# A change to a kernel

A Trainium2 kernel in raw Bass. Each change is traced through the code before it is run; then its result is given, and at the end why.

## The inputs

From the reference program:

~~~python
D_MODEL = 2048
BATCH = 1
SEQ = 256
DEPTH = 2
HEAD_DIM = 128
N_HEADS = D_MODEL // HEAD_DIM
H_DIFF = N_HEADS // 4
H_FOX = (N_HEADS - H_DIFF) // 2
H_DIL = N_HEADS - H_FOX - H_DIFF
DIFF_QK_DIM = HEAD_DIM // 2
DIFF_V_DIM = HEAD_DIM
DIL_PATTERNS = ((128, 1), (512, 4), (2048, 16))
Q_BLOCK = 128
NUM_BUCKETS = 32
MAX_DISTANCE = 2048
D_FF = 4 * D_MODEL
N_MOD = 6
RMS_EPS = 1e-6
FOX_QKV = 3 * H_FOX * HEAD_DIM
DIL_QKV = 3 * H_DIL * HEAD_DIM
DIFF_QK = 4 * H_DIFF * DIFF_QK_DIM
DIFF_V = H_DIFF * DIFF_V_DIM
P_IN = FOX_QKV + H_FOX + DIL_QKV + DIFF_QK + DIFF_V
SPLIT_IDX = [FOX_QKV, FOX_QKV + H_FOX, FOX_QKV + H_FOX + DIL_QKV, FOX_QKV + H_FOX + DIL_QKV + DIFF_QK]
kernel_name = "hybrid_fox_dilated_diff_adaln"
_drawn_inputs = setup_inputs
def setup_inputs(seed: int = 0) -> dict:
    key = jax.random.key(seed)
    ks = jax.random.split(key, 18)
    f32 = jnp.float32
    nrm = lambda k, shape, s: jax.random.normal(k, shape, f32) * s
    return {
        "x": nrm(ks[0], (BATCH, SEQ, D_MODEL), 1.0),
        "c": nrm(ks[1], (BATCH, D_MODEL), 1.0),
        "w_ada": nrm(ks[2], (DEPTH, D_MODEL, N_MOD * D_MODEL), 0.5 * D_MODEL ** -0.5),
        "b_ada": nrm(ks[3], (DEPTH, N_MOD * D_MODEL), 0.02),
        "norm1_g": 1.0 + nrm(ks[4], (DEPTH, D_MODEL), 0.05),
        "w_in": nrm(ks[5], (DEPTH, D_MODEL, P_IN), D_MODEL ** -0.5),
        "b_forget": 2.0 + nrm(ks[6], (DEPTH, H_FOX), 0.5),
        "lambda_q1": nrm(ks[7], (DEPTH, DIFF_QK_DIM), 0.1),
        "lambda_k1": nrm(ks[8], (DEPTH, DIFF_QK_DIM), 0.1),
        "lambda_q2": nrm(ks[9], (DEPTH, DIFF_QK_DIM), 0.1),
        "lambda_k2": nrm(ks[10], (DEPTH, DIFF_QK_DIM), 0.1),
        "diff_subln_g": 1.0 + nrm(ks[11], (DEPTH, DIFF_V_DIM), 0.05),
        "w_out": nrm(ks[12], (DEPTH, D_MODEL, D_MODEL), D_MODEL ** -0.5),
        "norm2_g": 1.0 + nrm(ks[13], (DEPTH, D_MODEL), 0.05),
        "w_mlp1": nrm(ks[14], (DEPTH, D_MODEL, D_FF), D_MODEL ** -0.5),
        "w_mlp2": nrm(ks[15], (DEPTH, D_FF, D_MODEL), D_FF ** -0.5),
        "rel_table": nrm(ks[16], (NUM_BUCKETS, H_DIL + H_DIFF), 0.5),
        "final_norm_g": 1.0 + nrm(ks[17], (D_MODEL,), 0.05),
    }
def setup_inputs(seed=0):
    import zlib
    import numpy as np
    out = dict(_drawn_inputs(seed))
    spreads = {}
    factors = {'lambda_q1': 3.587,
     'lambda_k1': 5.643,
     'lambda_q2': 8.0,
     'lambda_k2': 7.144,
     'diff_subln_g': 4.45}
    for name, (base, spread) in spreads.items():
        noise = np.random.default_rng([zlib.crc32(name.encode()), seed]).standard_normal(out[name].shape)
        drawn = base * np.exp(spread * noise) if base else spread * noise
        out[name] = __import__('jax').numpy.asarray(drawn.astype(out[name].dtype))
    for name, factor in factors.items():
        out[name] = (out[name] * factor).astype(out[name].dtype)
    return out
~~~

## The kernel

This version passes the check below. Parts that the changes do not touch are left out, as marked.

~~~python
from contextlib import ExitStack
import math
import numpy as np
import concourse.bass as bass
from concourse import mybir
F32 = mybir.dt.float32
F32R = mybir.dt.float32r
ALU = mybir.AluOpType
ACT = mybir.ActivationFunctionType
AX_X = mybir.AxisListType.X
P = 128
D = 2048
S = 256
DEPTH = 2
TB = S // P
KT = D // P
HD = 128
H_FOX, H_DIL, H_DIFF = 6, 6, 4
DQK = 64
# ... lines 20 to 23 left out
TOP = 3e38
NB = H_DIL + H_DIFF
NUM_BUCKETS, MAX_DISTANCE = 32, 2048
N = 512
CH = 8
RING = 4
GROUPS = 48
FF0 = 16
PART = 1024
PAIRS = 8
COL_FOX = 0
COL_F = 3 * H_FOX * HD
# ... lines 36 to 41 stand in the diff
TILES_11 = [1] * 6 + [0] * 2
TILES_OUT = [1] * 10 + [0] * 6 + [1] * 8 + [2] * 4 + [0] * 4
TILES_GATE2, TILES_NEXT = [1, 0, 1, 0] + [0] * 4, [1] * 4 + [0] * 4
START_TILES = 64
OWN_TILES = 128
PARTS = (START_TILES + OWN_TILES) // 16 * DEPTH
OUT_ORDER = ([(j, k) for j in (0, 1) for k in range(6)] + [(j, k) for j in (0, 1) for k in (6, 7)]
             + [(j, k) for j in (2, 3) for k in range(CH)])
# ... lines 50 to 75 left out
def trunk(nc, x, c, w_ada, b_ada, norm1_g, w_in, b_forget, lambda_q1, lambda_k1, lambda_q2, lambda_k2,
          diff_subln_g, w_out, norm2_g, w_mlp1, w_mlp2, rel_table, final_norm_g,
          hot, kinds, causal, tri, ident, flip, out):
    with ExitStack() as ctx:
# ... lines 80 to 84 left out
        x_res = sb("x_res", [P, TB, D])
        h_hi, h_lo = sb("h_hi", [P, KT, S], F32R), sb("h_lo", [P, KT, S], F32R)
# ... lines 87 to 104 left out
        ssq, ssum, msq, rstd = sb("ssq", [P, TB, 2]), sb("ssum", [P, TB]), sb("msq", [P, TB]), sb("rstd", [P, TB])
# ... lines 106 to 110 left out
        ps = ctx.enter_context(nc.psum_tensor("ps", [P, 8, 512], F32))
# ... lines 112 to 124 left out
        xn = area[:, 4096:6144].rearrange("p (b t n) -> p b t n", b=2, t=TB)
        h32 = area[:, 6144:7168].rearrange("p (b n) -> p b n", b=2)
# ... lines 127 to 144 left out
        mod_out = sem("mod_out")
# ... lines 146 to 150 left out
        stat_sum, stat_ms, stat_rstd = sem("stat_sum"), sem("stat_ms"), sem("stat_rstd")
        gsc_done = sem("gsc_done")
        xn_done = sem("xn_done")
        xt_done = sem("xt_done")
        h32_done, h_rounded, h_split = sem("h32_done"), sem("h_rounded"), sem("h_split")
# ... lines 156 to 171 left out
        bias_mm, dist_mm, dist_out, dist_saved, flipped_in, bias_out, lam_dot, lam_exp, lam_diff, lam_done = (sem(k) for k in (
# ... lines 173 to 179 left out
        def chunk_no(l, g):
            return CH * (GROUPS * l + g)
        W_IN_GROUPS, DVE_GROUPS, GATED_GROUPS = 12, 20, 12
# ... lines 183 to 186 left out
        def _(sp):
            def load_chunk(q, s, sources):
                sp.wait_ge(w_split, q + 1)
                for lo, width, src in sources:
                    sp.dma_start(w_raw[:, s, :, lo:lo + width], src).then_inc(w_landed[s], 32 // len(sources))
            def load_tile(layer, t, k, col):
# ... lines 193 to 205 stand in the diff
            sp.dma_start(rows_sb[48:80, :], norm2_g.rearrange("l (k p) -> (l k) p", p=P)).then_inc(s_rows, 16)
            sp.dma_start(ident_sb[:], ident).then_inc(s_rows, 16)
            for t in range(4):
                load_tile(0, t, t, 0)
# ... lines 210 to 215 left out
            for n, v in enumerate((lambda_q1, lambda_k1, lambda_q2, lambda_k2)):
                for l in range(DEPTH):
                    sp.dma_start(lam_sb[:, n, l, :], v[l:l + 1, :].to_broadcast([P, DQK])).then_inc(s_lam, 16)
            for l in range(DEPTH):
                sp.dma_start(sub_raw[:, l:l + 1], diff_subln_g[l].rearrange("(p a) -> p a", a=1)).then_inc(s_small, 16)
                for t in range(TB):
                    sp.dma_start(bf[:, l, t, :], b_forget[l:l + 1, :].to_broadcast([P, H_FOX])).then_inc(s_small, 16)
# ... lines 223 to 228 stand in the diff
                    sp.dma_start(scratch, by_dist).then_inc(dist_saved, 16)
                if t == 16:
                    sp.wait_ge(dist_saved, 16)
                    sp.dma_start(flipped, blocks).then_inc(flipped_in, 16)
            for l in range(DEPTH):
                wi = w_in[l].rearrange("(k p) n -> p k n", p=P)
# ... lines 235 to 265 stand in the diff
                    for n in range(sum(tiles_c[:s + 4]), sum(tiles_c[:s + 5])):
                        tile_c(n)
                for first in (0, 2):
                    counts = TILES_NEXT if first else TILES_GATE2
                    counts = [0] * 8 if first and l == DEPTH - 1 else counts
                    with sp.Fori(0, 2) as i:
                        def tile_e(n):
                            if first:
# ... lines 274 to 284 left out
            for n in range(4 * TB):
                t, j = n % TB, n // TB
                sp.wait_ge(y_final, n + 1)
                sp.dma_start(out[0, t * P:(t + 1) * P, N * j:N * j + N], x_res[:, t, N * j:N * j + N]).then_inc(s_out, 16)
            sp.wait_ge(s_out, 16 * 4 * TB)
        @block.gpsimd
        def _(pool):
            pool.sem_inc(w_split, RING)
            pool.sem_inc(w_used, RING)
# ... lines 294 to 300 left out
            def start_part(n, slot, free, layer, col):
# ... lines 302 to 305 left out
                pool.wait_ge(acc_zeroed, n + 1)
                pool.dma_start(ada_acc[0:1, slot, :], b_ada[layer:layer + 1, bass.ds(col, PART)]).then_inc(acc_bias[slot], 16)
            def inv_rms(n):
                pool.wait_ge(stat_ms, n + 1)
                pool.tensor_tensor(rstd[:], msq[:], half_neg[:, 0:TB], ALU.pow).then_inc(stat_rstd, 1)
            for n in range(4):
                start_part(n, n % 2, n - 1 if n >= 2 else None, 0, PART * n)
            for l in range(DEPTH):
                n0 = tiles0(l) // 16
                if l:
                    pool.wait_ge(f_logits, l)
                pool.dma_start(wf_raw[:], w_in[l][:, COL_F:COL_DIL].rearrange("(k p) n -> p k n", p=P)).then_inc(wf_landed, 16)
                start_part(n0, 0, n0 - 1, l, 2 * D)
                inv_rms(2 * l)
                with pool.Fori(0, 3) as i:
                    start_part(n0 + 1 + i, 1, n0 + 1 + i, l, 3 * D + PART * i)
                start_part(n0 + 4, 0, n0 + 3, l, 2 * D + PART)
                start_part(n0 + 5, 1, n0 + 4, l, 4 * D + PART)
                for a in range(2):
                    pool.wait_ge(yms_done, 2 * l + a + 1)
                    pool.tensor_tensor(yrs[:], yms[:], half_neg[:], ALU.pow).then_inc(yrs_done, 1)
                inv_rms(2 * l + 1)
                pool.wait_ge(h_split, 8 * (2 * l + 2))
                pool.memset(mlp_acc, 0.0).then_inc(acc_clear, 1)
                with pool.Fori(0, 2) as i:
                    start_part(n0 + 6 + i, 0, n0 + 6 + i, l, 5 * D + PART * i)
# ... lines 332 to 337 left out
        def _(act):
            def round_chunk(q, s, turn):
                act.wait_ge(w_landed[s], 32 * turn)
                act.wait_ge(w_used, q + 1)
                act.activation(w_hi[:, s], w_raw[:, s], ACT.Copy).then_inc(w_rounded, 1)
            def group(l, g, side, take_out, last=False):
                turn = 2 * GROUPS * l + 2 * g
                for n in range(4 if last else CH):
                    if n == 7:
                        take_out()
                    round_chunk(CH * GROUPS * l + CH * g + (n + 4), n % RING, turn + (2 + n // RING))
                    if n in side:
                        side[n]()
                if last:
                    take_out()
            def mod_column(n, dst):
                act.wait_ge(mod_summed, n + 1)
                act.activation(dst, ps[:, B_M, 0:8], ACT.Copy).then_inc(mod_out, 1)
            def mod_row(n, col):
                act.wait_ge(mod_summed, n + 1)
                act.activation(gate[:, bass.ds(col, N)], ps[:, B_Y, :], ACT.Copy)
                act.activation(gate[:, bass.ds(col + N, N)], ps[:, B_M, :], ACT.Copy).then_inc(mod_out, 1)
            def qkv_out(l, g, slot, bank):
                act.wait_ge(w_used, RING + CH * GROUPS * l + CH * g + CH)
                act.activation(qkv[:, slot, 0, :], ps[:, bank, :], ACT.Copy)
                act.activation(qkv[:, slot, 1, :], ps[:, bank + 1, :], ACT.Copy).then_inc(out_act, 1)
# ... lines 364 to 367 left out
            def exps(pair, maps):
                act.wait_ge(z_done, pair + 1)
                for m in range(maps):
                    for b in range(TB):
                        r = z[:, m, P * b:P + 2 * P * b]
                        last = act.activation(r, r, ACT.Exp, scale=-1.0, bias=low[:, 2 * m + b:2 * m + b + 1],
                                              accum_out=den[:, 2 * m + b:2 * m + b + 1])
                last.then_inc(exp_done, 1)
            def p_copy(pair):
                act.wait_ge(p_turned, pair + 1)
                act.activation(p_t[:, 0, :], ps[:, B_T, 0:384], ACT.Copy)
                act.activation(p_t[:, 1, :], ps[:, B_T + 1, 0:384], ACT.Copy).then_inc(p_copied, 1)
# ... lines 380 to 383 left out
            def y_squares(pair):
                act.wait_ge(y_done, pair + 1)
                for m in range(4):
                    last = act.activation(y32[:, m * P:(m + 1) * P], ps[:, B_Y, m * P:(m + 1) * P], ACT.Square,
                                          accum_out=yss[:, m:m + 1])
                last.then_inc(ysq_done, 1)
# ... lines 390 to 394 left out
            def squares_ahead(n, groups):
                act.wait_ge(out_dve, groups)
                for t in range(TB):
                    if t:
                        act.wait_ge(sq_done, 4 * n + 1)
                    act.activation(squares[0], x_res[:, t, 0:3 * N], ACT.Square, accum_out=ssq[:, t, 0:1]).then_inc(sq_done, 1)
            def squares_rest(n, firsts, groups):
                for t in range(TB):
# ... lines 403 to 407 left out
                    act.activation(squares[1], x_res[:, t, 3 * N:D], ACT.Square, accum_out=ssq[:, t, 1:2]).then_inc(sq_done, 1)
            def build_h(n):
                act.wait_ge(gsc_done, n + 1)
                for u in range(8):
                    act.wait_ge(xt_done, 8 * n + u + 1)
                    if u >= 2:
# ... lines 414 to 420 stand in the diff
                    act.activation(h_hi[:, 2 * u:2 * u + 2, :], h32[:, u % 2, :].rearrange("p (a n) -> p a n", a=2),
                                   ACT.Copy).then_inc(h_rounded, 1)
            act.wait_ge(rows_turned, 1)
            act.activation(cols[:], ps[:, B_T, 0:80], ACT.Copy).then_inc(cols_done, 1)
# ... lines 425 to 427 left out
            act.activation(by_dist, ps[0:NB, 0, 0:383], ACT.Copy).then_inc(dist_out, 1)
            for h in range(0, NB, 2):
                act.wait_ge(bias_mm, h // 2 + 1)
                act.activation(bias[:, h:h + 2, :], ps[:, h // 2 % 4, :].rearrange("p (a n) -> p a n", a=2), ACT.Copy)\
                   .then_inc(bias_out, 1)
            act.wait_ge(s_x, 32)
            act.wait_ge(fill_done, 1)
            for t in range(TB):
# ... lines 436 to 444 stand in the diff
                    squares_ahead(2 * l, DVE_GROUPS * l - 1)
                    squares_rest(2 * l, GATED_GROUPS * l, DVE_GROUPS * l)
                build_h(2 * l)
                def round_forget():
                    act.wait_ge(wf_landed, 16 * (l + 1))
                    act.activation(wf_hi[:], wf_raw[:], ACT.Copy).then_inc(wf_rounded, 1)
                def log_forget():
                    act.wait_ge(f_x, l + 1)
                    act.activation(fa[:], fx[:], ACT.Abs).then_inc(f_a, 1)
                    act.wait_ge(f_a, l + 1)
# ... lines 455 to 461 stand in the diff
                group(l, 1, {3: forget_copy, 5: lambda: mod_row(n0, 0)}, lambda: qkv_out(l, 1, 1, PAIR_T))
                with act.Fori(0, 3) as i:
                    def mixer(pair, k):
                        return {0: lambda: qk_copy(pair, HD ** -0.5), 1: lambda: exps(pair, 2),
                                3: lambda: p_copy(pair), 4: lambda: y_round(pair, k)}
                    group(l, 3 * i + 2, mixer(2 * i + pair0, 2 * i), lambda: qkv_out(l, 3 * i + 2, 2, PAIR_B))
                    group(l, 3 * i + 3, mixer(2 * i + (pair0 + 1), 2 * i + H_FOX), lambda: qkv_out(l, 3 * i + 3, 0, PAIR_A))
                    mods2 = mods[:, 1].rearrange("p a k -> p (a k)")
                    group(l, 3 * i + 4, {5: lambda: mod_column(i + (n0 + 1), mods2[:, bass.ds(8 * i, 8)])},
                          lambda: qkv_out(l, 3 * i + 4, 1, PAIR_T))
# ... lines 472 to 476 left out
                side = {0: lambda: qk_copy(pair, DQK ** -0.5), 2: lambda: exps(pair, 4), 5: lambda: p_copy(pair),
# ... lines 478 to 486 left out
                def quarter(first, i):
                    f = i + (4 * l + first)
                    for j in range(8):
                        def squared():
                            for b in range(2):
# ... lines 492 to 494 left out
                                act.activation(u32[:, b, :], ps[:, B_T + b, :], ACT.Square).then_inc(u32_done, 1)
# ... lines 496 to 499 left out
                        def relu():
                            act.wait_ge(w_used, 8 * CH * i + (RING + chunk_no(l, FF0) + 8 * CH * first + CH * (j + 1)))
                            bank = PAIR_A if j % 2 == 0 else PAIR_B
                            act.activation(u_tok[:, 0, :], ps[:, bank, :], ACT.Relu)
                            act.activation(u_tok[:, 1, :], ps[:, bank + 1, :], ACT.Relu).then_inc(relu_done, 1)
# ... lines 505 to 524 left out
        def _(dve):
            def split_chunk(q, s):
                dve.wait_ge(w_rounded, q + 1)
                dve.tensor_tensor(w_lo[:, s], w_raw[:, s], w_hi[:, s].bitcast(F32), ALU.subtract).then_inc(w_split, 1)
# ... lines 529 to 535 left out
            def group(l, g, counts, tile, side, take_out, last=False):
                for n in range(4 if last else CH):
                    if n == 7:
                        take_out()
                    split_chunk(CH * GROUPS * l + CH * g + (n + 4), n % RING)
                    for m in range(sum(counts[:n]), sum(counts[:n + 1])):
                        tile(m)
                    if n in side:
                        side[n]()
                if last:
                    take_out()
# ... lines 547 to 568 left out
            def diff_weights(l, pair, n):
# ... lines 570 to 572 left out
                dve.tensor_scalar(rlam[:], rden[:, 4:8], neglam[:, l:l + 1], None, ALU.mult).then_inc(rlam_done, 1)
                for m in range(2):
                    for b in range(TB):
                        r = z[:, m, P * b:P + 2 * P * b]
                        last = dve.tensor_scalar(r, r, rden[:, 2 * m + b:2 * m + b + 1], None, ALU.mult)
                last.then_inc(first_scaled, 1)
                dve.wait_ge(rlam_done, n + 1)
                dve.wait_ge(first_scaled, n + 1)
                for m in range(2):
                    for b in range(TB):
                        at = slice(P * b, P + 2 * P * b)
                        last = dve.scalar_tensor_tensor(out=z[:, m, at], in0=z[:, 2 + m, at],
                                                        scalar=rlam[:, 2 * m + b:2 * m + b + 1], in1=z[:, m, at],
                                                        op0=ALU.mult, op1=ALU.add)
                last.then_inc(p_done, 1)
            def y_split(pair, k):
                dve.wait_ge(y_hi, pair + 1)
                dve.tensor_tensor(u_lo[:, bass.ds(k, 2), :], ps[:, B_Y, :].rearrange("p (a n) -> p a n", a=2),
                                  u_hi[:, bass.ds(k, 2), :].bitcast(F32), ALU.subtract).then_inc(y_lo, 1)
            def y_norm(n):
                dve.wait_ge(ysq_done, n + 1)
                dve.tensor_scalar(yms[:], yss[:], 1.0 / HD, EPS, ALU.mult, ALU.add).then_inc(yms_done, 1)
                dve.wait_ge(yrs_done, n + 1)
                for m in range(4):
                    last = dve.tensor_scalar(y32[:, m * P:(m + 1) * P], ps[:, B_Y, m * P:(m + 1) * P], yrs[:, m:m + 1],
                                             None, ALU.mult)
                last.then_inc(yn_done, 1)
            def y_split_diff(pair, k):
                dve.wait_ge(y_hi, pair + 1)
                dve.tensor_tensor(u_lo[:, k:k + 2, :], y32.rearrange("p (a n) -> p a n", a=2),
                                  u_hi[:, k:k + 2, :].bitcast(F32), ALU.subtract).then_inc(y_lo, 1)
            def add_gated(d, gated_before, used, bank, col):
                dve.wait_ge(w_used, RING + used)
                if not (isinstance(d, int) and d == 0):
                    dve.wait_ge(out_dve, d)
                for t in range(TB):
                    dve.tensor_tensor(gated[:, t, :], ps[:, bank + t, :], gate[:, col:col + N], ALU.mult)\
                       .then_inc(gated_done, 1)
                for t in range(TB):
                    dve.wait_ge(gated_done, 2 * gated_before + t + 1)
                    dve.tensor_tensor(x_res[:, t, col:col + N], x_res[:, t, col:col + N], gated[:, t, :], ALU.add)\
                       .then_inc((x_first, out_dve)[t], 1)
            def norm_stats(n):
                dve.wait_ge(sq_done, 4 * n + 4)
# ... lines 617 to 649 stand in the diff
                    last = dve.tensor_tensor_reduce(lam_junk[:, 2 * a + l], lam_sb[:, 2 * a, l], lam_sb[:, 2 * a + 1, l],
                                                    1.0, 0.0, ALU.mult, ALU.add, lam_s[:, 2 * a + l:2 * a + l + 1])
            last.then_inc(lam_dot, 1)
            dve.wait_ge(lam_exp, 1)
            dve.tensor_tensor(lam_d[:], lam_e[:, 2:4], lam_e[:, 0:2], ALU.subtract).then_inc(lam_diff, 1)
            dve.wait_ge(lam_diff, 1)
            dve.wait_ge(s_small, 16 * 3 * DEPTH)
            for l in range(DEPTH):
                dve.tensor_scalar(neglam[:, l:l + 1], lam_d[:, l:l + 1], -lam_init(l), None, ALU.add)
                dve.tensor_scalar(sub_col[:, l:l + 1], sub_raw[:, l:l + 1], 1.0 - lam_init(l), None, ALU.mult)\
                   .then_inc(lam_done, 1)
            dve.wait_ge(cols_done, 1)
# ... lines 662 to 674 stand in the diff
                def forget_logits():
                    dve.wait_ge(f_logits, l + 1)
                    dve.tensor_tensor(fx[:], ps[:, B_M, 0:TB * H_FOX].rearrange("p (t h) -> p t h", t=TB), bf[:, l], ALU.add)\
                       .then_inc(f_x, 1)
                    dve.wait_ge(f_x, l + 1)
                    dve.tensor_scalar(fm[:], fx[:], 0.0, None, ALU.min).then_inc(f_min, 1)
                def forget_logs():
                    dve.wait_ge(f_min, l + 1)
                    dve.wait_ge(f_l, l + 1)
                    dve.tensor_tensor(lf[:], fm[:], fl[:], ALU.subtract).then_inc(f_log, 1)
                tile_a = lambda m: sum_tile(t0, m, 0, in0 + 1)
                group(l, 0, TILES_0, tile_a, {0: split_forget, 7: lambda: (forget_logits(), forget_logs())}, nothing)
                group(l, 1, TILES_1, lambda m: tile_a(8 + m), {}, nothing)
                with dve.Fori(0, 3) as i:
                    def tile_b(first):
                        return lambda m: sum_tile(16 * i + (t0 + 16), first + m, 1, i + (in1 + 1))
                    def own_rows():
                        dve.wait_ge(f_copied, l + 1)
                        for a in range(2):
                            last = dve.tensor_scalar(f_one[0:H_FOX, a, :], f_row[0:H_FOX, :],
                                                     ident_sb[0:H_FOX, bass.ds(2 * i + a, 1)], None, ALU.mult)
                        last.then_inc(f_masked, 1)
                    def take_bias():
                        dve.tensor_copy(pair_bias, bias[:, bass.ds(2 * i, 2), :]).then_inc(bias_taken, 1)
# ... lines 699 to 707 left out
                def tile_c(m):
# ... lines 709 to 777 left out
                for t in range(TB):
                    dve.wait_ge(acc_gated, TB * l + t + 1)
                    dve.tensor_tensor(x_res[:, t, :], x_res[:, t, :], mlp_acc[:, t, :], ALU.add).then_inc(acc_added, 1)
# ... lines 781 to 789 left out
            dve.wait_ge(stat_rstd, 2 * DEPTH + 1)
            for n in range(4 * TB):
                t, j = n % TB, n // TB
                dve.scalar_tensor_tensor(out=x_res[:, t, N * j:N * j + N], in0=x_res[:, t, N * j:N * j + N],
                                         scalar=rstd[:, t:t + 1], in1=final_g[:, N * j:N * j + N],
                                         op0=ALU.mult, op1=ALU.mult).then_inc(y_final, 1)
        @block.tensor
        def _(pe):
            def multiply(q, s, k, hi, lo, bank, first, last):
                pe.wait_ge(w_split, RING + q + 1)
                for a in range(2):
                    for t in range(TB):
# ... lines 802 to 805 left out
                        mm = pe.matmul(o, x_hi, w_lo[:, s, a, :], start=False, stop=last and a == 1)
                mm.then_inc(w_used, 1)
            def group(q, hi, lo, bank, side={}, ahead={}):
                for c in range(CH):
                    if c in ahead:
                        ahead[c]()
                    multiply(q + c, c % RING, c, hi, lo, bank, c == 0, c == CH - 1)
                    if c in side:
                        side[c]()
            def sum_columns(n, slot):
                pe.wait_ge(a_done, 16 * n + 20)
                if not (isinstance(n, int) and n == 0):
                    pe.wait_ge(mod_out, n)
                for m in range(8):
                    mm = pe.matmul(ps[:, B_M, m:m + 1], ada_acc[:, slot, m * P:(m + 1) * P], ones[:, 0:1], start=True, stop=True)
                mm.then_inc(mod_summed, 1)
            def sum_rows(n, slot):
                pe.wait_ge(a_done, 16 * n + 20)
# ... lines 824 to 848 stand in the diff
                    for a in range(2):
                        for t in range(TB):
                            mm = pe.transpose(ps[:, B_T + b, a * S + t * P:a * S + (t + 1) * P],
                                              qkv[:, slot, t, col + a * HD:col + (a + 1) * HD], ident_sb[:])
                mm.then_inc(qk_turned, 1)
            def score(pair, kind, parts, fox_pairs=None):
                pe.wait_ge(qk_copied, pair + 1)
                pe.wait_ge(y_lo, pair + 1)
                pe.wait_ge(mod_out, parts)
                if kind == "fox":
                    pe.wait_ge(f_masked, fox_pairs)
                for a in range(2):
                    for b in range(TB):
                        keys = P * (b + 1)
                        o = ps[:, B_Y + a, P * b:P * b + keys]
                        mm = pe.matmul(o, q_t[:, a * S + b * P:a * S + (b + 1) * P], k_t[:, a * S:a * S + keys],
                                       start=True, stop=kind != "fox")
                        if kind == "fox":
                            pe.matmul(o, f_one[0:H_FOX, a, b * P:(b + 1) * P], ones[0:H_FOX, 0:keys], start=False, stop=False)
                            mm = pe.matmul(o, minus[:, :], f_one[0:H_FOX, a, 0:keys], start=False, stop=True)
                mm.then_inc(scored, 1)
            def score_diff(pair, parts):
                pe.wait_ge(qk_copied, pair + 1)
                pe.wait_ge(y_lo, pair + 1)
                pe.wait_ge(mod_out, parts)
                for a in range(2):
                    for m in range(2):
                        r = slice(DQK * m, DQK * (m + 1))
                        for b in range(TB):
                            keys = P * (b + 1)
                            mm = pe.matmul(ps[:, B_T + 2 * a + m, P * b:P * b + keys],
                                           q_t[r, a * S + b * P:a * S + (b + 1) * P], k_t[r, a * S:a * S + keys],
                                           start=True, stop=True)
                mm.then_inc(scored, 1)
            def turn_p(pair):
                pe.wait_ge(p_done, pair + 1)
                for a in range(2):
                    for n in range(3):
                        mm = pe.transpose(ps[:, B_T + a, n * P:(n + 1) * P], z[:, a, n * P:(n + 1) * P], ident_sb[:])
                mm.then_inc(p_turned, 1)
            def mix(pair, slot, col):
                pe.wait_ge(p_copied, pair + 1)
                for a in range(2):
                    v = [qkv[:, slot, t, col + a * HD:col + (a + 1) * HD] for t in range(TB)]
                    pe.matmul(ps[:, B_Y, a * S:(a + 1) * S], v[0], p_t[:, a, 0:S], start=True, stop=False)
                    mm = pe.matmul(ps[:, B_Y, a * S + P:(a + 1) * S], v[1], p_t[:, a, S:384], start=False, stop=True)
                mm.then_inc(y_done, 1)
            def mix_diff(pair, slot, col):
                pe.wait_ge(p_copied, pair + 1)
                for a in range(2):
# ... lines 899 to 902 left out
                    mm = pe.matmul(o[1], p_t[:, a, 2 * P:3 * P], v[1], start=False, stop=True)
                mm.then_inc(y_done, 1)
            def turn_y(n):
                pe.wait_ge(yn_done, n + 1)
                for m in range(4):
                    mm = pe.transpose(ps[:, B_M, m * P:(m + 1) * P], y32[:, m * P:(m + 1) * P], ident_sb[:])
                mm.then_inc(yn_turned, 1)
            pe.wait_ge(s_rows, 64)
            pe.transpose(ps[:, B_T, 0:80], rows_sb, ident_sb[0:80, 0:80]).then_inc(rows_turned, 1)
            pe.wait_ge(s_const, 96)
            pe.matmul(ps[0:NB, 0, 0:383], table_sb, hot_sb, start=True, stop=True).then_inc(dist_mm, 1)
            pe.wait_ge(flipped_in, 16)
            for h in range(0, NB, 2):
                if h // 2 >= 4:
                    pe.wait_ge(bias_out, h // 2 - 3)
# ... lines 918 to 928 stand in the diff
                    for k in range(KT):
                        x_hi, x_lo = (v[:, k, t * P:(t + 1) * P] for v in (h_hi, h_lo))
                        o = ps[:, B_M, t * H_FOX:(t + 1) * H_FOX]
                        pe.matmul(o, x_hi, wf_hi[:, k, :], start=k == 0, stop=False)
                        pe.matmul(o, x_lo, wf_hi[:, k, :], start=False, stop=False)
                        mm = pe.matmul(o, x_hi, wf_lo[:, k, :], start=False, stop=k == KT - 1)
                mm.then_inc(f_logits, 1)
                def cumulate():
                    pe.wait_ge(f_log, l + 1)
                    o = ps[0:H_FOX, B_M, :]
                    pe.matmul(o[:, 0:P], lf[:, 0, :], tri_sb[:], start=True, stop=True)
                    pe.matmul(o[:, P:S], lf[:, 0, :], ones[:, 0:P], start=True, stop=False)
                    pe.matmul(o[:, P:S], lf[:, 1, :], tri_sb[:], start=False, stop=True).then_inc(f_sums, 1)
# ... lines 942 to 945 left out
                with pe.Fori(0, 3) as i:
                    q, pf, pd = 3 * CH * i + chunk_no(l, 2), 2 * i + pair0, 2 * i + (pair0 + 1)
                    parts = i + (n0 + 1)
# ... lines 949 to 966 left out
                side = {1: lambda: turn_qk(pair, outs + 12, (1, 0), (2, 0)), 3: lambda: score_diff(pair, n0 + 4),
                        6: lambda: turn_p(pair), 7: lambda: mix_diff(pair, 2, S), 9: lambda: turn_y(2 * l + 1),
                        13: lambda: (pe.wait_ge(y_lo, pair + 2), sum_rows(n0 + 4, 0)),
                        30: lambda: sum_columns(n0 + 5, 1)}
                for s, (j, k) in enumerate(OUT_ORDER):
                    bank = PAIR_A if j % 2 == 0 else PAIR_B
# ... lines 973 to 976 left out
                        else:
                            pe.wait_ge(out_dve, DVE_GROUPS * l + j - 1)
                    if j < 2 and k >= 6:
# ... lines 980 to 990 stand in the diff
                        before = 4 * i + (DVE_GROUPS * l + 4 + 4 * first)
                        for j in range(8):
                            def turn_hidden():
# ... lines 994 to 997 left out
                                for b in range(2):
                                    for a in range(2):
                                        for t in range(TB):
                                            col = (2 * b + a) * P
# ... lines 1002 to 1008 stand in the diff
                                pe.wait_ge(out_dve, before + j - 5)
                            if 1 <= j <= 4:
                                side[2] = turn_hidden
                            if j == 4:
                                ahead = {0: lambda: pe.wait_ge(u_split, 8 * f + 8), 6: lambda: pe.wait_ge(u_split, 8 * f + 9),
                                         7: lambda: pe.wait_ge(u_split, 8 * f + 10)}
                            if first and l < DEPTH - 1 and j in (4, 7):
                                side[1 + 5 * (j // 7)] = lambda: sum_columns(2 * i + (n0 + 8 + j // 7), j // 7)
                            if not first and j == 7:
# ... lines 1018 to 1034 left out
~~~

## The check

Each version is built for the chip and then run in the instruction-level simulator with its race detector on. The run must end, and the outputs must be finite and agree with the reference within bounds. A version can fail by a data race, a semaphore race, a deadlock, NaN or inf, wrong values, a read of memory that it has not written, or a refusal by the build. The simulator fills memory that was never written with NaN and refuses most reads of bytes that still belong to an earlier tile.

## Change 1, to the kernel above

~~~diff
--- before.py
+++ after.py
@@ -36,6 +36,7 @@
 COL_DIL = COL_F + H_FOX
 COL_DIFF = COL_DIL + 3 * H_DIL * HD
 PAIR_A, PAIR_B, PAIR_T = 0, 2, 4
+NORM_BANKS = (4, 5, 2, 3, 6, 7, 4, 5)
 B_T, B_Y, B_M = 4, 6, 7
 TILES_0, TILES_1 = [1] * 8, [2] * 4 + [0] * 4
 TILES_B = [[1] * 6 + [0] * 2, [1] * 6 + [0] * 2, [1] * 4 + [0] * 4]
@@ -193,13 +194,22 @@
                 sp.wait_ge(a_done, t + 1)
                 sp.dma_start(ada_raw[:, k % 4, :], w_ada[layer, k * P:(k + 1) * P, bass.ds(col, PART)])\
                   .then_inc(a_landed[k % 4], 16)
-            def group(q, sources, before, tiles):
-                for c in range(CH):
+            def group(q, sources, before, tiles, loaded=0):
+                for c in range(loaded, CH):
                     load_chunk(q + c, c % RING, sources(c))
                     counts, first, tile = before if c < 4 else tiles
                     at = c + 4 if c < 4 else c - 4
                     for n in range(first + sum(counts[:at]), first + sum(counts[:at + 1])):
                         tile(n)
+            def two(wi, first, second):
+                return lambda c: [(a * S, S, wi[:, 2 * c:2 * c + 2, bass.ds(col, S)])
+                                  for a, col in enumerate((first, second))]
+            def fox_qk(wi, i):
+                return two(wi, COL_FOX + S * i, COL_FOX + H_FOX * HD + S * i)
+            def fox_v_dil_q(wi, i):
+                return two(wi, COL_FOX + 2 * H_FOX * HD + S * i, COL_DIL + S * i)
+            def dil_kv(wi, i):
+                return two(wi, COL_DIL + H_DIL * HD + S * i, COL_DIL + 2 * H_DIL * HD + S * i)
             none = ([0] * 8, 0, None)
             sp.dma_start(rows_sb[0:16, :], c.rearrange("b (k p) -> (b k) p", p=P)).then_inc(s_rows, 16)
             sp.dma_start(rows_sb[16:48, :], norm1_g.rearrange("l (k p) -> (l k) p", p=P)).then_inc(s_rows, 16)
@@ -223,6 +233,9 @@
             for t in range(TB):
                 sp.dma_start(x_res[:, t, :], x[0, t * P:(t + 1) * P, :]).then_inc(s_x, 16)
             for t in range(4, START_TILES):
+                if t == 48:
+                    for s in range(RING):
+                        load_chunk(s, s, fox_qk(w_in[0].rearrange("(k p) n -> p k n", p=P), 0)(s))
                 load_tile(0, t, t % 16, t // 16 * PART)
                 if t == 8:
                     sp.wait_ge(dist_out, 1)
@@ -235,31 +248,22 @@
                 wo = w_out[l].rearrange("(k p) n -> p k n", p=P)
                 w1 = w_mlp1[l].rearrange("(k p) n -> p k n", p=P)
                 w2 = w_mlp2[l].rearrange("(k p) n -> p k n", p=P)
-                def two(first, second):
-                    return lambda c: [(a * S, S, wi[:, 2 * c:2 * c + 2, bass.ds(col, S)])
-                                      for a, col in enumerate((first, second))]
-                def fox_qk(i):
-                    return two(COL_FOX + S * i, COL_FOX + H_FOX * HD + S * i)
-                def fox_v_dil_q(i):
-                    return two(COL_FOX + 2 * H_FOX * HD + S * i, COL_DIL + S * i)
-                def dil_kv(i):
-                    return two(COL_DIL + H_DIL * HD + S * i, COL_DIL + 2 * H_DIL * HD + S * i)
                 t0 = tiles0(l)
                 tile_a = lambda n: load_tile(l, t0 + n, n, 2 * D)
-                group(chunk_no(l, 0), fox_qk(0), none, (TILES_0, 0, tile_a))
-                group(chunk_no(l, 1), fox_v_dil_q(0), (TILES_0, 0, tile_a), (TILES_1, 8, tile_a))
+                group(chunk_no(l, 0), fox_qk(wi, 0), none, (TILES_0, 0, tile_a), loaded=0 if l else RING)
+                group(chunk_no(l, 1), fox_v_dil_q(wi, 0), (TILES_0, 0, tile_a), (TILES_1, 8, tile_a))
                 def triple(i, qk, qv):
                     tile = lambda n: load_tile(l, t0 + 16 + 16 * i + n, n, 3 * D + PART * i)
                     q = chunk_no(l, 2) + 3 * CH * i
-                    group(q, dil_kv(i), none, (TILES_B[0], 0, tile))
+                    group(q, dil_kv(wi, i), none, (TILES_B[0], 0, tile))
                     group(q + CH, qk, (TILES_B[0], 0, tile), (TILES_B[1], 6, tile))
                     group(q + 2 * CH, qv, (TILES_B[1], 6, tile), (TILES_B[2], 12, tile))
                 with sp.Fori(0, 2) as i:
-                    triple(i, fox_qk(i + 1), fox_v_dil_q(i + 1))
-                triple(2, two(COL_DIFF, COL_DIFF + 512), two(COL_DIFF + S, COL_DIFF + 1024))
+                    triple(i, fox_qk(wi, i + 1), fox_v_dil_q(wi, i + 1))
+                triple(2, two(wi, COL_DIFF, COL_DIFF + 512), two(wi, COL_DIFF + S, COL_DIFF + 1024))
                 def tile_c(n):
                     load_tile(l, t0 + 64 + n, n % 16, (2 * D if n < 16 else 4 * D) + PART)
-                group(chunk_no(l, 11), two(COL_DIFF + 512 + S, COL_DIFF + 1024 + S), none, (TILES_11, 0, tile_c))
+                group(chunk_no(l, 11), two(wi, COL_DIFF + 512 + S, COL_DIFF + 1024 + S), none, (TILES_11, 0, tile_c))
                 tiles_c = TILES_11 + TILES_OUT
                 for s, (j, k) in enumerate(OUT_ORDER):
                     load_chunk(chunk_no(l, 12) + s, s % RING, [(0, N, wo[:, 2 * k:2 * k + 2, N * j:N * j + N])])
@@ -414,7 +418,7 @@
                         act.wait_ge(h_split, 8 * n + u - 1)
                     for a in range(2):
                         k = 2 * u + a
-                        last = act.activation(h32[:, u % 2, a * S:(a + 1) * S], ps[:, B_T + u % 2, a * S:(a + 1) * S],
+                        last = act.activation(h32[:, u % 2, a * S:(a + 1) * S], ps[:, NORM_BANKS[u], a * S:(a + 1) * S],
                                               ACT.Identity, scale=gsc[:, k:k + 1], bias=mods[:, n % 2, 0, k:k + 1])
                     last.then_inc(h32_done, 1)
                     act.wait_ge(h32_done, 8 * n + u + 1)
@@ -436,9 +440,10 @@
                 act.activation(area[:, D * (t + 1):D * (t + 2)], x_res[:, t, :], ACT.Square, accum_out=ssq[:, t, 0:1])\
                    .then_inc(sq_done, 2)
             for n in range(4):
+                if n == 3:
+                    for s in range(RING):
+                        round_chunk(s, s, 1)
                 mod_column(n, mods[:, 0, n // 2, 8 * (n % 2):8 * (n % 2) + 8])
-            for n in range(RING):
-                round_chunk(n, n, 1)
             for l in range(DEPTH):
                 n0, pair0, last_layer = tiles0(l) // 16, PAIRS * l, l == DEPTH - 1
                 if l:
@@ -455,7 +460,7 @@
                     act.activation(fe[:], fa[:], ACT.Exp, scale=-1.0).then_inc(f_e, 1)
                     act.wait_ge(f_e, l + 1)
                     act.activation(fl[:], fe[:], ACT.Ln, bias=1.0).then_inc(f_l, 1)
-                group(l, 0, {0: round_forget, 7: log_forget}, lambda: qkv_out(l, 0, 0, PAIR_B))
+                group(l, 0, {0: round_forget, 7: log_forget}, lambda: qkv_out(l, 0, 0, PAIR_A))
                 def forget_copy():
                     act.wait_ge(f_sums, l + 1)
                     act.activation(f_row[0:H_FOX, :], ps[0:H_FOX, B_M, 0:S], ACT.Copy).then_inc(f_copied, 1)
@@ -617,33 +622,32 @@
                 dve.tensor_tensor(ssum[:], ssq[:, :, 0], ssq[:, :, 1], ALU.add).then_inc(stat_sum, 1)
                 dve.wait_ge(stat_sum, n + 1)
                 dve.tensor_scalar(msq[:], ssum[:], 1.0 / D, EPS, ALU.mult, ALU.add).then_inc(stat_ms, 1)
-            def norm(n, parts):
-                norm_stats(n)
+            def scale_piece(n, s):
+                if s == 0:
+                    dve.wait_ge(stat_rstd, n + 1)
+                if s >= 2:
+                    dve.wait_ge(xt_done, 8 * n + 2 * s - 2)
+                for t in range(TB):
+                    last = dve.tensor_scalar(xn[:, s % 2, t, :], x_res[:, t, N * s:N * s + N], rstd[:, t:t + 1],
+                                             None, ALU.mult)
+                last.then_inc(xn_done, 1)
+            def gain_scale(n, parts):
                 dve.wait_ge(mod_out, parts)
                 gain = cols[:, 16 + 32 * (n % 2) + KT * (n // 2):32 + 32 * (n % 2) + KT * (n // 2)]
                 dve.scalar_tensor_tensor(out=gsc[:], in0=mods[:, n % 2, 1, :], scalar=1.0, in1=gain,
                                          op0=ALU.add, op1=ALU.mult).then_inc(gsc_done, 1)
-                dve.wait_ge(stat_rstd, n + 1)
-                def piece(s):
-                    if s >= 2:
-                        dve.wait_ge(xt_done, 8 * n + 2 * s - 2)
-                    for t in range(TB):
-                        last = dve.tensor_scalar(xn[:, s % 2, t, :], x_res[:, t, N * s:N * s + N], rstd[:, t:t + 1],
-                                                 None, ALU.mult)
-                    last.then_inc(xn_done, 1)
-                def lows(s):
-                    for u in (2 * s, 2 * s + 1):
-                        dve.wait_ge(h_rounded, 8 * n + u + 1)
-                        dve.tensor_tensor(h_lo[:, 2 * u:2 * u + 2, :], h32[:, u % 2, :].rearrange("p (a n) -> p a n", a=2),
-                                          h_hi[:, 2 * u:2 * u + 2, :].bitcast(F32), ALU.subtract).then_inc(h_split, 1)
-                piece(0)
-                piece(1)
-                lows(0)
-                piece(2)
-                lows(1)
-                piece(3)
-                lows(2)
-                lows(3)
+            def lows(n, s):
+                for u in (2 * s, 2 * s + 1):
+                    dve.wait_ge(h_rounded, 8 * n + u + 1)
+                    dve.tensor_tensor(h_lo[:, 2 * u:2 * u + 2, :], h32[:, u % 2, :].rearrange("p (a n) -> p a n", a=2),
+                                      h_hi[:, 2 * u:2 * u + 2, :].bitcast(F32), ALU.subtract).then_inc(h_split, 1)
+            def norm(n, parts):
+                gain_scale(n, parts)
+                norm_stats(n)
+                for s in range(4):
+                    scale_piece(n, s)
+                for s in range(4):
+                    lows(n, s)
             dve.wait_ge(s_lam, 16 * 4 * DEPTH)
             for a in range(2):
                 for l in range(DEPTH):
@@ -662,13 +666,25 @@
             for t in range(START_TILES):
                 n = t // 16
                 sum_tile(16 * n, t % 16, n % 2, n // 2 + 1)
-            for s in range(RING):
-                split_chunk(s, s)
+                if t == 24:
+                    norm_stats(0)
+                if t == 32:
+                    scale_piece(0, 0)
+                    scale_piece(0, 1)
+                if t in range(54, 54 + RING):
+                    split_chunk(t - 54, t - 54)
             for l in range(DEPTH):
                 t0, n0, pair0, last_layer = tiles0(l), tiles0(l) // 16, PAIRS * l, l == DEPTH - 1
                 in0, in1 = 2 + 6 * l, 2 + 6 * l
                 nothing = lambda: None
-                norm(2 * l, n0)
+                if l:
+                    norm(2 * l, n0)
+                else:
+                    gain_scale(0, n0)
+                    scale_piece(0, 2)
+                    scale_piece(0, 3)
+                    for s in range(4):
+                        lows(0, s)
                 def split_forget():
                     dve.wait_ge(wf_rounded, l + 1)
                     dve.tensor_tensor(wf_lo[:], wf_raw[:], wf_hi[:].bitcast(F32), ALU.subtract).then_inc(wf_split, 1)
@@ -824,25 +840,21 @@
                 pe.wait_ge(mod_out, n)
                 pe.matmul(ps[:, B_Y, :], ones[:, 0:P], ada_acc[:, slot, 0:N], start=True, stop=True)
                 pe.matmul(ps[:, B_M, :], ones[:, 0:P], ada_acc[:, slot, N:2 * N], start=True, stop=True).then_inc(mod_summed, 1)
-            def turn_piece(n, s):
+            def turn_piece(n, s, parts):
                 pe.wait_ge(xn_done, 4 * n + s + 1)
-                if s:
-                    pe.wait_ge(h32_done, 8 * n + 2 * s)
+                if s == 2:
+                    pe.wait_ge(mod_out, parts)
+                if s == 3:
+                    pe.wait_ge(h32_done, 8 * n + 2)
                 for u in range(2):
                     for a in range(2):
                         for t in range(TB):
                             col = (2 * u + a) * P
-                            mm = pe.transpose(ps[:, B_T + u, a * S + t * P:a * S + (t + 1) * P],
+                            mm = pe.transpose(ps[:, NORM_BANKS[2 * s + u], a * S + t * P:a * S + (t + 1) * P],
                                               xn[:, s % 2, t, col:col + P], ident_sb[:])
                     mm.then_inc(xt_done, 1)
-            def norm_group(n, q, bank, side={}):
-                def need(c):
-                    pe.wait_ge(h_split, 8 * n + c + 1)
-                turn_piece(n, 0)
-                turn_piece(n, 1)
-                group(q, h_hi, h_lo, bank, side, {
-                    0: lambda: need(0), 1: lambda: (turn_piece(n, 2), need(1)), 2: lambda: (turn_piece(n, 3), need(2)),
-                    3: lambda: need(3), 4: lambda: need(4), 5: lambda: need(5), 6: lambda: need(6), 7: lambda: need(7)})
+            def need_h(n):
+                return {c: (lambda c=c: pe.wait_ge(h_split, 8 * n + c + 1)) for c in range(CH)}
             def turn_qk(pair, outs, q, k):
                 pe.wait_ge(out_act, outs)
                 for b, (slot, col) in enumerate((q, k)):
@@ -918,11 +930,17 @@
                 pe.matmul(ps[:, h // 2 % 4, :], flip_sb, flipped[:, h:h + 2, :], start=True, stop=True).then_inc(bias_mm, 1)
             pe.wait_ge(fill_done, 1)
             for n in range(4):
+                if n == 3:
+                    turn_piece(0, 0, 0)
+                    pe.wait_ge(bias_out, NB // 2)
+                    turn_piece(0, 1, 0)
                 sum_columns(n, n % 2)
             for l in range(DEPTH):
                 n0, pair0 = tiles0(l) // 16, PAIRS * l
                 outs = W_IN_GROUPS * l
-                norm_group(2 * l, chunk_no(l, 0), PAIR_B)
+                for s in range(0 if l else 2, 4):
+                    turn_piece(2 * l, s, n0)
+                group(chunk_no(l, 0), h_hi, h_lo, PAIR_A, ahead=need_h(2 * l))
                 pe.wait_ge(wf_split, l + 1)
                 pe.wait_ge(mod_out, n0)
                 for t in range(TB):
@@ -980,11 +998,8 @@
                         pe.wait_ge(y_lo, pair0 + k + 2)
                     multiply(chunk_no(l, 12) + s, s % RING, k, u_hi, u_lo, bank, k == 0, k == CH - 1)
                     side.get(s, lambda: None)()
-                turn_piece(2 * l + 1, 0)
-                turn_piece(2 * l + 1, 1)
-                turn_piece(2 * l + 1, 2)
-                turn_piece(2 * l + 1, 3)
-                pe.wait_ge(h_split, 8 * (2 * l + 2))
+                for s in range(4):
+                    turn_piece(2 * l + 1, s, n0 + 6)
                 for first in (0, 2):
                     with pe.Fori(0, 2) as i:
                         f = i + (4 * l + first)
@@ -1002,7 +1017,7 @@
                                             mm = pe.transpose(ps[:, B_T + b, a * S + t * P:a * S + (t + 1) * P],
                                                               u_tok[:, t, col:col + P], ident_sb[:])
                                     mm.then_inc(relu_turned, 1)
-                            ahead, side = {}, {}
+                            ahead, side = need_h(2 * l + 1) if j == 0 and not first else {}, {}
                             if j in (0, 1):
                                 pe.wait_ge(out_dve, before + j - 1)
                             if j in (6, 7):
~~~

### Trace

1. Inventory, in diff order.
- `NORM_BANKS = (4, 5, 2, 3, 6, 7, 4, 5)` is new.
- SP `group` gains `loaded`. The `two`/`fox_qk` helpers move and take `wi`.
- SP loads chunks 0..3 at t == 48 (`w_raw`, `w_landed`), and layer 0 group 0 starts at c = 4.
- ACT `build_h` reads `NORM_BANKS[u]`. `round_chunk` 0..3 goes before `mod_column(3)`. Group 0 leaves from PAIR_A.
- DVE `norm` is split into `gain_scale`, `scale_piece` and `lows`. In the start loop, `norm_stats(0)` follows t == 24, `scale_piece(0, 0)` and `(0, 1)` follow t == 32, and splits follow t = 54..57.
- PE `turn_piece` has new banks and waits, and `need_h` replaces `norm_group`. Two pieces turn before `sum_columns(3)`. Group 0 goes into PAIR_A. The second norm no longer waits for all of `h_split`.

2. SP chunk loads. `load_chunk` waits `w_split` at q + 1 = 1..4. The pool's `pool.sem_inc(w_split, RING)` supplies 4 at once, and DVE can add only after a chunk has been loaded and rounded. Each slot gets two sources of 16, so `w_landed[s]` = 32, which is turn 1 of `round_chunk`. With `loaded=RING`, c runs 4..7, and the skipped trips used `none`, whose counts are zero, so no tile is lost. Chunk 4 waits `w_split` 5, which is the split of chunk 0. This count closes.

3. ACT and DVE chunks. Rounding chunk s needs `w_used` s + 1, given by `pool.sem_inc(w_used, RING)`. It comes after `mod_column(2)`, which needs `mod_summed` 3. The DVE split at t = 54 needs `w_rounded` 1. Part 2 ends at tile 47, so part 2's sum can finish before tile 54, provided DVE reaches tile 47. SP issues the chunks before tile 48. No cycle lies in this piece alone.

4. Early PSUM banks. `turn_piece(0, 0, 0)` writes banks 4 and 5. Bank 4 was read by the `cols` copy, and `dve.wait_ge(cols_done, 1)` stands before the DVE start loop, so `xn_done` 1 implies that read ended. Piece 1 writes banks 2 and 3 after `pe.wait_ge(bias_out, NB // 2)` = 5, all five bias copies. Part sums use bank 7 in columns 0:8, and piece 2 reaches banks 6 and 7 only after `mod_out` n0 = 4. Piece 3 reuses banks 4 and 5 after `h32_done` 2, the reads of u = 0 and 1. These close.

5. Who raises `stat_rstd` for the early pieces? `scale_piece(0, 0)` begins with `dve.wait_ge(stat_rstd, n + 1)`, which is 1. The only printed increment is in the pool's `inv_rms(n)`: wait `stat_ms` 1, then the pow with `.then_inc(stat_rstd, 1)`. `norm_stats(0)` after t = 24 gives `stat_ms` 1, needing `sq_done` 4: ACT makes two increments of 2 before `mod_column(0)`. So the input side is ready.

6. Where does the pool reach `inv_rms(0)`? The pool hunk is absent from the diff, so its order stands: `start_part` for 0, 1, 2, 3; then for l = 0 the `wf_raw` DMA, `start_part(n0, 0, n0 - 1, l, 2 * D)`, and only then `inv_rms(2 * l)`. With n0 = 64 // 16 = 4, the call in front is `start_part(4, 0, 3, 0, 4096)`.

7. What does free = 3 demand? Lines 302 to 305 of `start_part` are left out. The arguments fix the meaning by count: part 2 in slot 0 has free 1 (part 0 summed), part 3 in slot 1 has free 2 (part 1 summed), part 4 in slot 0 has free 3 (part 2 summed). Later, part 9 in slot 1 has free 8, meaning part 7 is summed. Whichever of `mod_summed` or `mod_out` the hidden line names, part 4 cannot be prepared in `ada_acc[:, 0]` until part 2, which lives there, has been taken. Visible below it are `pool.wait_ge(acc_zeroed, n + 1)` and the bias DMA into that same slot.

8. When is part 2 taken? PE `sum_columns(2, 0)` waits `a_done` at 16 * 2 + 20 = 52. The SP wait `a_done >= t + 1` paired with a four-deep `ada_raw` ring means a head start of 4, so 52 is 48 summed tiles, through t = 47. Check on part 1: 36 is 32 tiles, through t = 31, which agrees with one part per 16 tiles.

9. Run DVE by hand. Tiles 0..24 run, then `norm_stats(0)`. Tiles 25..32 run: at t = 32 part 2 has one of its 16 tiles. `a_done` stands at 4 + 33 = 37. PE passes `sum_columns(1)` at 36 and blocks in `sum_columns(2)` at 52. The pool passes `start_part(3, 1, 2)` and blocks in `start_part(4, 0, 3)`. DVE next executes `scale_piece(0, 0)` and waits for `stat_rstd` 1.

10. Can anything break the circle? DVE waits on the pool's pow; the pool waits on the sum of part 2; PE waits on tiles 33..47, which only DVE sums, later in the same stream. ACT is in `mod_column(2)`, waiting for `mod_summed` 3. SP, with a ring of four, runs to about tile 36 and waits on `a_done`. The Trainium skill describes each engine as having its own instruction stream and synchronizing through semaphores, so a blocked wait is not skipped. In the old code `norm` came after all 64 tiles, so part 2 was long summed when DVE asked for `stat_rstd`. The suspicion is followed to a closed cycle.

11. Remaining places, briefly. For n = 1, piece 2 writes banks 6 and 7 after `mod_out` n0 + 6, and `need_h(1)` guards each chunk c with `h_split` 8 + c + 1, the same index that `lows` fills. In `norm`, all `scale_piece` calls precede `lows`; piece 3 of `xn` waits `xt_done` 8n + 4, raised by the turn of piece 1, and PE's piece 3 waits for `h32_done` 8n + 2, which ACT reaches without `h_split`. No cycle there. Group 0 in PAIR_A (banks 0 and 1) matches `qkv_out(l, 0, 0, PAIR_A)`.

12. Weighing. The new bank and chunk orderings examined hold up, but the wait for `stat_rstd` after tile 32 sits before the tiles that the pool's earlier `start_part(4, ...)` needs. It does not depend on timing. The only reservation is the hidden body of `start_part`, whose meaning the slot counts pin down. The forecast is that the run stops in the start loop with every compute engine waiting.

Verdict before the run: it deadlocks (chance of passing: 4 in 100).

### Result

The version deadlocked.

~~~text
DeadlockException: Deadlock detected!
simulate(): machine quiescent with 10 timeline(s) still parked — deadlock:
  Core 0: PL waits for PE, PE waits for DVE, DVE waits for PL.
  The program has branches, so an instruction said to be still to come may never run.
  Core 0: PL is stuck at I-4558 (EventSemaphore, just before kernel.py:309): mod_summed (Sem115) is 2 and must be >= 3. PE I-11691 (Matmult, kernel.py:836) would add 1, but comes 8 instructions after I-11683, where PE is stuck; 13 more instructions would add to it.
  Core 0: PE is stuck at I-11683 (EventSemaphore, just before kernel.py:836): a_done (Sem111) is 37 and must be >= 52. DVE I-8192 (TensorScalarPtr, kernel.py:539) would add 1, but comes 5 instructions after I-8186, where DVE is stuck; 222 more instructions would add to it.
  Core 0: DVE is stuck at I-8186 (TensorScalarPtr, kernel.py:631): stat_rstd (Sem124) is 0 and must be >= 1. PL I-4563 (TensorTensor, kernel.py:314) would add 1, but comes 4 instructions after I-4558, where PL is stuck; 4 more instructions would add to it.
  Core 0: SP is stuck at I-157 (DMACopy, kernel.py:195): a_done (Sem111) is 37 and must be >= 38. DVE I-8192 (TensorScalarPtr, kernel.py:539) wou
~~~

## Trying a fix

Steps 5 to 10 found this circle: PL's `mod_summed` 2 against 3 is `start_part(4, 0, 3, ...)`, PE's `a_done` 37 against 52 is `sum_columns(2, 0)`, and DVE's `stat_rstd` 0 against 1 is `scale_piece(0, 0)`. Moving `inv_rms` ahead of that part keeps the early pieces.

~~~diff
--- before.py
+++ after.py
@@ -320,6 +320,6 @@
                     pool.wait_ge(f_logits, l)
                 pool.dma_start(wf_raw[:], w_in[l][:, COL_F:COL_DIL].rearrange("(k p) n -> p k n", p=P)).then_inc(wf_landed, 16)
+                inv_rms(2 * l)
                 start_part(n0, 0, n0 - 1, l, 2 * D)
-                inv_rms(2 * l)
                 with pool.Fori(0, 3) as i:
                     start_part(n0 + 1 + i, 1, n0 + 1 + i, l, 3 * D + PART * i)
~~~

The pow now needs `stat_ms` 1, raised after tile 24, and `start_part(3, ...)`, whose `mod_summed` 2 follows tile 31. Both precede DVE's wait after tile 32. In layer 1, `norm_stats(2)` needs `mod_out` 16, so it does not depend on part 16. All counts stay the same. The remaining risk is a second fault that the early stop hid, likely in a left-out alias of `w_raw` or `area`. Chance of passing: 82 in 100.

The patched version passed the check.

The run confirms that moving `inv_rms` ends the circle and that no second fault shows; the patched version was not run on a chip. The patch cures the fault and keeps the early pieces. It gives up one overlap in layer 1, where preparing part n0 now also waits for the pow. The forecast's `mod_summed` 2 for part 3 and its part number 16 rest on left-out lines, the bodies of `start_part` and `tiles0`.

## Why change 1 failed

The deciding rule is from the code and the message: each engine's stream is in order, and a wait whose increment depends on that same wait never ends. The Trainium skill's overview gives each engine its own instruction stream, and its hang page lists unsatisfiable semaphore waits as a cause. Before the change, `norm` came after all 64 start tiles. A chip would hang too (not run).

The trace in hindsight. The forecast was right, by the real cause. Steps 5 to 10 decided it, and step 9, the hand run, gave the very counts at which the engines stopped.

Step 7 rested on the left-out body of `start_part` and left open which semaphore free = 3 names. The message settles that it is `mod_summed`, with the count 3. Step 10's "about tile 36" for SP also fits, since SP is stuck needing 38. ACT's position in `mod_column(2)` is likely; the printed part of the message does not show it. The trace named no second fault, and the patched version passed without one.

To carry over. When a wait is moved ahead of work it used to follow, find its producer on the other engine and list every wait before it in that stream. Check that none depends on work now behind the moved wait.
